# A change to a kernel

A Trainium2 kernel in Tile. Each change is traced through the code before it is run; then its result is given, and at the end why.

## The inputs

From the reference program:

~~~python
D_MODEL = 2048
BATCH = 1
SEQ = 512
DEPTH = 1
DEC_BATCH = 8
DEC_SEQ = 4
PAST_LEN = 4096
PAGE_SIZE = 128
MIX_WIDTH = D_MODEL
ATTN_WIDTH = MIX_WIDTH // 2
POOL_WIDTH = MIX_WIDTH - ATTN_WIDTH
HEAD_DIM = 64
N_HEADS_A = ATTN_WIDTH // HEAD_DIM
DILATED_CONFIGS = ((128, 1), (512, 4), (2048, 16))
MAX_WINDOW = max(w for w, _ in DILATED_CONFIGS)
BLOCK = 128
POOL_WINDOWS = (2, 4, 8, 16)
N_POOL_GROUPS = len(POOL_WINDOWS)
POOL_GROUP_DIM = POOL_WIDTH // N_POOL_GROUPS
POOL_STATE = max(POOL_WINDOWS) - 1
NUM_BUCKETS = 32
MAX_DISTANCE = MAX_WINDOW
D_FF = -(-8 * D_MODEL // (3 * 256)) * 256
IN_COLS = 3 * ATTN_WIDTH + POOL_WIDTH
EPS = 1e-6
kernel_name = "hymba_dilated_pool_decoder_step"
_drawn_inputs = setup_inputs
def setup_inputs(seed: int = 0) -> dict:
    key = jax.random.key(seed)
    ks = jax.random.split(key, 16)
    win_cache = min(MAX_WINDOW, PAST_LEN)
    nrm = jax.random.normal
    f32 = jnp.float32
    return {
        "x_prompt": nrm(ks[0], (BATCH, SEQ, D_MODEL), f32),
        "x_sample": nrm(ks[1], (DEC_BATCH, DEC_SEQ, D_MODEL), f32),
        "cache_k": nrm(ks[2], (DEPTH, DEC_BATCH, win_cache, N_HEADS_A, HEAD_DIM), f32),
        "cache_v": nrm(ks[3], (DEPTH, DEC_BATCH, win_cache, N_HEADS_A, HEAD_DIM), f32),
        "state_pool": nrm(ks[4], (DEPTH, DEC_BATCH, POOL_STATE, POOL_WIDTH), f32),
        "rel_bias": 0.5 * nrm(ks[5], (NUM_BUCKETS, N_HEADS_A), f32),
        "norm_mix": 1.0 + 0.05 * nrm(ks[6], (DEPTH, D_MODEL), f32),
        "w_in": nrm(ks[7], (DEPTH, D_MODEL, IN_COLS), f32) * D_MODEL ** -0.5,
        "w_pool": nrm(ks[8], (DEPTH, N_POOL_GROUPS, POOL_GROUP_DIM, POOL_GROUP_DIM), f32) * POOL_GROUP_DIM ** -0.5,
        "pool_scale": 1.0 + 0.05 * nrm(ks[9], (DEPTH, POOL_WIDTH), f32),
        "w_out": nrm(ks[10], (DEPTH, MIX_WIDTH, D_MODEL), f32) * MIX_WIDTH ** -0.5,
        "norm_ffn": 1.0 + 0.05 * nrm(ks[11], (DEPTH, D_MODEL), f32),
        "w_gate": nrm(ks[12], (DEPTH, D_MODEL, D_FF), f32) * D_MODEL ** -0.5,
        "w_up": nrm(ks[13], (DEPTH, D_MODEL, D_FF), f32) * D_MODEL ** -0.5,
        "w_down": nrm(ks[14], (DEPTH, D_FF, D_MODEL), f32) * D_FF ** -0.5,
        "norm_final": 1.0 + 0.05 * nrm(ks[15], (D_MODEL,), f32),
    }
def setup_inputs(seed=0):
    import zlib
    import numpy as np
    out = dict(_drawn_inputs(seed))
    spreads = {}
    factors = {}
    for name, (base, spread) in spreads.items():
        noise = np.random.default_rng([zlib.crc32(name.encode()), seed]).standard_normal(out[name].shape)
        drawn = base * np.exp(spread * noise) if base else spread * noise
        out[name] = __import__('jax').numpy.asarray(drawn.astype(out[name].dtype))
    for name, factor in factors.items():
        out[name] = (out[name] * factor).astype(out[name].dtype)
    return out
~~~

## The kernel

This version passes the check below.

~~~python
import math
from collections import deque
from contextlib import ExitStack
import numpy as np
import concourse.bass as bass
import concourse.tile as tile
from concourse import mybir
F32 = mybir.dt.float32
F32R = mybir.dt.float32r
AF = mybir.ActivationFunctionType
ALU = mybir.AluOpType
AX = mybir.AxisListType
PSUM = bass.MemoryType.PSUM
DRAM = bass.MemoryType.DRAM
P = 128
DM = 2048
KT = DM // P
SEQ = 512
DB, DT = 8, 4
NS = DB * DT
TOK = SEQ + NS
HALF = TOK // 2
H, DH = 16, 64
FF = 5632
NFF = FF // P
NB = 32
WC = 2048
EPS = 1e-6
NEG = -1.0e30
CONFIGS = ((128, 1), (512, 4), (2048, 16))
POOL_W = (2, 4, 8, 16)
PST = 15
KEYS = [i for i in range(WC - 512) if i % 16 < DT] + list(range(WC - 512, WC))
NK = len(KEYS)
NJ = NK // P
NL = NK + NS
HL = NL // 2
NK1 = HL - NS
PIECE = 2048
U_ORDER = [6, 7, 4, 5, 2, 3, 0, 1]
CHUNK = 8
def bucket(d):
    if d < NB // 2:
        return max(d, 0)
    v = np.log(np.float32(d) / np.float32(NB // 2)) / np.float32(math.log(WC / (NB // 2))) * np.float32(NB // 2)
    return min(NB // 2 + int(v), NB - 1)
def mult(d):
    return sum(1 for w, s in CONFIGS if 0 <= d <= w and d % s == 0)
def split12(x):
    m, e = np.frexp(np.float64(x))
    hi = np.ldexp(np.round(m * 4096) / 4096, e)
    return np.float32(hi), np.float32(np.float64(x) - hi)
def constants():
    c = {}
    c33 = np.zeros((NB + 1, 640), np.float32)
    for x in range(640):
        d = 511 - x
        n = mult(d)
        if n:
            c33[bucket(d), x] = 1.0
            c33[NB, x] = math.log(n)
        else:
            c33[NB, x] = NEG
    c["c33"] = c33
    boh = np.zeros((P, NL), np.float32)
    brow = np.zeros((16, NL), np.float32)
    for k in range(NL):
        for t in range(DT):
            d = WC + t - KEYS[k] if k < NK else t - (k - NK) % DT
            n = mult(d)
            if n:
                boh[t * NB + bucket(d), k] = 1.0
                brow[t, k], brow[4 + t, k] = split12(math.log(n))
            else:
                brow[t, k] = NEG
        if k >= NK:
            for b in range(DB):
                if b != (k - NK) // DT:
                    brow[8 + b, k] = NEG
    c["boh"], c["brow"] = boh, brow
    r = np.arange(P)
    rh, rb, rl, rt = r // 64, r // 8 % 8, r // 4 % 2, r % 4
    sel = np.zeros((16, P), np.float32)
    for t in range(DT):
        sel[t] = sel[4 + t] = rt == t
    for b in range(DB):
        sel[8 + b] = rb == b
    c["sel"] = sel
    c["delta"] = (r[:, None] // NB == np.arange(DT)[None]).astype(np.float32)
    vm = (rb[:, None, None] % 4 == np.arange(4)[None, :, None]) & (rl[:, None, None] == np.arange(P)[None, None] // 64)
    c["vmask"] = vm.astype(np.float32)
    c["sel64"] = ((rh * 32 + rb * 4 + rt)[:, None] == np.arange(64)[None]).astype(np.float32)
    c["rcnt"] = np.ascontiguousarray(np.broadcast_to(1.0 / np.arange(1, 17, dtype=np.float32), (P, 16)))
    c["ident"] = np.eye(P, dtype=np.float32)
    return c
class Stream:
    def __init__(self, nc, pool, units, width, ahead_dma, ahead_prep, held):
        self.nc, self.pool, self.units, self.width = nc, pool, units, width
        self.ahead_dma, self.ahead_prep, self.held = ahead_dma, ahead_prep, held
        self.nd = self.np = self.nu = 0
        self.raw, self.parts = {}, {}
    def load(self, upto):
        while self.nd < min(len(self.units), upto):
            ap = self.units[self.nd]
            t = self.pool.tile([P, self.width, P], F32, tag="raw", name="raw", bufs=self.ahead_dma)
            self.nc.sync.dma_start(t[:, :ap.shape[1]], ap)
            self.raw[self.nd] = (t, ap.shape[1])
            self.nd += 1
    def prep(self, upto):
        nc = self.nc
        bufs = self.ahead_prep + self.held
        while self.np < min(len(self.units), upto):
            self.load(self.np + 1)
            t, n = self.raw.pop(self.np)
            hi = self.pool.tile([P, self.width, P], F32R, tag="whi", name="whi", bufs=bufs)
            lo = self.pool.tile([P, self.width, P], F32R, tag="wlo", name="wlo", bufs=bufs)
            nc.scalar.activation(hi[:, :n], t[:, :n], AF.Copy)
            nc.vector.tensor_sub(lo[:, :n], t[:, :n], hi[:, :n].bitcast(F32))
            self.parts[self.np] = (hi, lo, n)
            self.np += 1
    def next(self):
        self.prep(self.nu + 1 + self.ahead_prep)
        self.load(self.np + self.ahead_dma)
        r = self.parts.pop(self.nu)
        self.nu += 1
        return r
def program(ctx, tc, a):
    nc = tc.nc
    ctx.enter_context(tc.manual_schedule())
    def pool(name, side="left", **k):
        return tc.tile_pool(name=name, bufs=1, side=side, **k)
    cst = ctx.enter_context(pool("cst"))
    dr = ctx.enter_context(tc.tile_pool(name="dr", bufs=1, space=DRAM))
    pacc = ctx.enter_context(tc.tile_pool(name="pacc", bufs=1, space=PSUM))
    dma = nc.sync.dma_start
    gains = cst.tile([P, 3, KT], F32, name="gains")
    nc.scalar.dma_start(gains, a["gains"])
    ones = cst.tile([P, P], F32, name="ones")
    nc.gpsimd.memset(ones, 1.0 / DM)
    mixd = [dr.tile([P, TOK], F32, name=f"mixd{i}") for i in range(KT)]
    x1d = [dr.tile([P, TOK], F32, name=f"x1d{i}") for i in range(KT)]
    def two(t):
        return t.rearrange("p (a b) -> p a b", a=2)
    def acc_tile():
        return pacc.tile([P, 2, 512], F32, tag="acc", name="acc", bufs=2)
    def mm3(acc, wh, wl, xh, xl, i, kt, start, stop):
        for h in range(2):
            c = slice(h * HALF, (h + 1) * HALF)
            o = acc[:, h, :HALF]
            nc.tensor.matmul(o, wh[:, i, :], xh[:, kt, c], start=start, stop=False)
            nc.tensor.matmul(o, wh[:, i, :], xl[:, kt, c], start=False, stop=False)
            nc.tensor.matmul(o, wl[:, i, :], xh[:, kt, c], start=False, stop=stop)
    def inv_rms(pool, ssum, acc, out):
        for h in range(2):
            nc.tensor.matmul(acc[:, h, :HALF], ones, ssum[:, h * HALF:(h + 1) * HALF], start=True, stop=True)
        v = pool.tile([P, TOK], F32, name="rv", tag="rv")
        s = pool.tile([P, TOK], F32, name="rs", tag="rs")
        nc.vector.tensor_scalar(two(v), acc[:, :, :HALF], EPS, None, op0=ALU.add)
        nc.scalar.activation(s, v, AF.Sqrt)
        nc.vector.reciprocal(out, s)
        nc.vector.tensor_mul(s, out, out)
        nc.vector.tensor_mul(s, s, v)
        nc.vector.tensor_scalar(s, s, -0.5, 1.5, op0=ALU.mult, op1=ALU.add)
        nc.vector.tensor_mul(out, out, s)
    UW = 4
    NU = KT // UW
    u_order = U_ORDER
    order = []
    for hp in range(8):
        order += [hp, 8 + hp, 16 + hp]
    order += [24 + ft for ft in u_order]
    col = lambda w, nt, u: w[nt][:, UW * u:UW * u + UW, :]
    units = []
    for u in range(NU):
        units += [col(a["w_in"], nt, u) for nt in order[:2]]
    for nt in order[2:]:
        units += [col(a["w_in"], nt, u) for u in range(NU)]
    for nt in range(KT):
        units += [col(a["w_out"], nt, u) for u in range(NU)]
    chunks = [(c, min(CHUNK, NFF - c)) for c in range(0, NFF, CHUNK)]
    for c, n in chunks:
        for f in range(c, c + n):
            for w in ("w_gate", "w_up"):
                units += [col(a[w], f, u) for u in range(NU)]
        for nt in range(KT):
            units += [a["w_down"][nt][:, k:k + UW, :] for k in range(c, c + n, UW)]
    pa = ExitStack()
    wpa = ctx.enter_context(pool("wpa"))
    ws = Stream(nc, wpa, units, UW, 5, 2, 2)
    hp_ = pa.enter_context(pool("hp"))
    hH = hp_.tile([P, KT, TOK], F32R, name="hH")
    hL = hp_.tile([P, KT, TOK], F32R, name="hL")
    rinv = hp_.tile([P, TOK], F32, name="rinv")
    ep = ctx.enter_context(pool("ep", side="right"))
    psx = ExitStack()
    pS = psx.enter_context(tc.tile_pool(name="pS", bufs=1, space=PSUM))
    accq, acck = acc_tile(), acc_tile()
    with pool("st", side="right") as sp:
        ssum = sp.tile([P, TOK], F32, name="ssum")
        xts = [None] * KT
        def load_x(lo, hi):
            for kt in range(lo, hi):
                xts[kt] = sp.tile([P, TOK], F32, name="xt", tag="xt", bufs=KT)
                dma(xts[kt], a["xT"][kt])
        def norm_step(kt):
            x = xts[kt]
            gcol = gains[:, 0, kt:kt + 1]
            nc.scalar.activation(hH[:, kt, :], x, AF.Copy, scale=gcol)
            nc.vector.scalar_tensor_tensor(hL[:, kt, :], x, gcol, hH[:, kt, :].bitcast(F32), op0=ALU.mult,
                                           op1=ALU.subtract)
        def square_step(kt):
            if kt == 0:
                nc.scalar.activation(ssum, xts[kt], AF.Square)
            else:
                sq = sp.tile([P, TOK], F32, name="sq", tag="sq", bufs=2)
                nc.scalar.activation(sq, xts[kt], AF.Square)
                nc.vector.tensor_add(ssum, ssum, sq)
        load_x(0, 1)
        ws.load(2)
        load_x(1, 4)
        ws.load(4)
        load_x(4, 8)
        ws.load(5)
        load_x(8, KT)
        norm_step(0)
        ws.prep(2)
        norm_step(1)
        for u in range(NU):
            wq, wk = ws.next(), ws.next()
            for i in range(UW):
                kt = UW * u + i
                if kt + 2 < KT:
                    norm_step(kt + 2)
                square_step(kt)
                for acc, w in ((accq, wq), (acck, wk)):
                    mm3(acc, w[0], w[1], hH, hL, i, kt, kt == 0, kt == KT - 1)
        racc = pS.tile([P, 2, 512], F32, tag="samp", name="racc")
        inv_rms(sp, ssum, racc, rinv)
    ra = ExitStack()
    at = ra.enter_context(pool("at", side="right"))
    pieces = []
    for g in range(4):
        for kh in range(2):
            for bl in range(4):
                pieces.append((a["ck0"] if kh == 0 else a["ck1"])[g, bl])
        for j in range(NJ):
            pieces.append(a["cv"][g, j])
    NBUF = 3
    loaded = deque()
    state = {"n": 0}
    ident = at.tile([P, P], F32, name="ident")
    rb33 = at.tile([NB + 1, H], F32, name="rb33")
    rb4 = at.tile([P, H], F32, name="rb4")
    delta = at.tile([P, DT], F32, name="delta")
    bohR = at.tile([P, NL], F32R, name="bohR")
    browR = at.tile([16, NL], F32R, name="browR")
    selR = at.tile([16, P], F32R, name="selR")
    vmask = at.tile([P, 4, P], F32, name="vmask")
    sel64 = at.tile([P, 64], F32, name="sel64")
    btH = at.tile([P, 4, P], F32R, name="btH")
    btL = at.tile([P, 4, P], F32R, name="btL")
    qz = [at.tile([P, 2, 160], F32, name=f"qz{i}") for i in range(4)]
    qd = [at.tile([P, 2, 32], F32, name=f"qd{i}") for i in range(4)]
    kn = [at.tile([P, NS], F32, name=f"kn{i}") for i in range(4)]
    vn = [at.tile([P, P], F32, name=f"vn{i}") for i in range(4)]
    pt7 = at.tile([P, P], F32, name="pt7")
    fd = dr.tile([H, P, 640], F32, name="fd")
    kvp = [None]
    def load_piece():
        n = state["n"]
        if n < len(pieces):
            src = pieces[n]
            t = kvp[0].tile([P, PIECE], F32, tag="kv", name="kv", bufs=NBUF)
            w = src.shape[1] * src.shape[2]
            v = t[:, :w].rearrange("p (c k) -> p c k", c=src.shape[1])
            dma(v, src)
            loaded.append(v)
            state["n"] = n + 1
    def setup_steps():
        for t in qz + qd + vn + [pt7]:
            nc.gpsimd.memset(t, 0.0)
        with pool("tmp", side="right") as tmp:
            nc.gpsimd.memset(rb33, 1.0)
            dma(rb33[:NB], a["rel_bias"])
            c33 = tmp.tile([NB + 1, 640], F32, name="c33")
            dma(c33, a["c33"])
            dma(ident, a["ident"])
            for t in range(DT):
                dma(rb4[t * NB:(t + 1) * NB], a["rel_bias"])
            dma(delta, a["delta"])
            boh = tmp.tile([P, NL], F32, name="boh")
            dma(boh, a["boh"])
            brow = tmp.tile([16, NL], F32, name="brow")
            dma(brow, a["brow"])
            sel = tmp.tile([16, P], F32, name="sel")
            dma(sel, a["sel"])
            dma(vmask, a["vmask"])
            dma(sel64, a["sel64"])
            yield
            f_sb = tmp.tile([H, 640], F32, name="f_sb")
            fps = pS.tile([P, 2, 512], F32, tag="samp", name="fps")
            for i in range(2):
                nc.tensor.matmul(fps[:H, i, :320], rb33, c33[:, 320 * i:320 * i + 320], start=True, stop=True)
            nc.vector.tensor_copy(f_sb.rearrange("p (a b) -> p a b", a=2), fps[:H, :, :320])
            dma(fd, f_sb[:, None, :].to_broadcast([H, P, 640]))
            yield
            rbH = tmp.tile([P, H], F32R, name="rbH")
            rbL = tmp.tile([P, H], F32R, name="rbL")
            nc.scalar.activation(rbH, rb4, AF.Copy)
            nc.vector.tensor_sub(rbL, rb4, rbH.bitcast(F32))
            nc.scalar.activation(bohR, boh, AF.Copy)
            nc.scalar.activation(browR, brow, AF.Copy)
            nc.scalar.activation(selR, sel, AF.Copy)
            yield
            for src, dst in ((rbH, btH), (rbL, btL)):
                for g in range(4):
                    for hpl in range(2):
                        for hl in range(2):
                            h = 4 * g + 2 * hpl + hl
                            o = dst[:, g, hpl * 64:hpl * 64 + 64].rearrange("p (b l t) -> p b l t", b=DB, l=2)[:, :, hl]
                            nc.vector.tensor_scalar(o, delta[:, None, :].to_broadcast([P, DB, DT]),
                                                    src[:, h:h + 1].bitcast(F32), None, op0=ALU.mult)
                    if g % 2:
                        yield
        kvp[0] = ra.enter_context(pool("kvp", side="right"))
        for _ in range(NBUF):
            load_piece()
        yield
    qT, kT, vT, spl = {}, {}, {}, {}
    def q_out(hp, acc):
        qT[hp] = ep.tile([P, TOK], F32, name="qT", tag="tA")
        nc.vector.scalar_tensor_tensor(two(qT[hp]), acc[:, :, :HALF], DH ** -0.5, two(rinv), op0=ALU.mult, op1=ALU.mult)
    def k_out(hp, acc):
        kT[hp] = ep.tile([P, TOK], F32, name="kT", tag="tB")
        nc.vector.tensor_mul(two(kT[hp]), acc[:, :, :HALF], two(rinv))
        dma(a["k"][hp], kT[hp])
    def v_out(hp, acc):
        vT[hp] = at.tile([P, TOK], F32, name="vT", tag="vT", bufs=2)
        nc.vector.tensor_mul(two(vT[hp]), acc[:, :, :HALF], two(rinv))
        dma(a["v"][hp], vT[hp])
    def spread(hp):
        q, k = qT.pop(hp), kT.pop(hp)
        p = hp % 4
        for hl in range(2):
            r = slice(64 * hl, 64 * hl + 64)
            qs = q[r, SEQ:].rearrange("p (h b t) -> p h b t", h=2, b=4)
            z = qz[p][r].rearrange("p h (b c) -> p h b c", b=4)[:, :, :, 4 * hl:4 * hl + 4]
            nc.vector.tensor_copy(z, qs)
            d = qd[p][r].rearrange("p h (b c) -> p h b c", b=4)[:, :, :, 4 * hl:4 * hl + 4]
            nc.vector.tensor_copy(d, qs)
        nc.vector.tensor_copy(kn[p], k[:, SEQ:])
        t = []
        for n, s in (("q", q), ("k", k)):
            hi = at.tile([P, SEQ], F32R, name=n + "h", tag=n + "h")
            lo = at.tile([P, SEQ], F32R, name=n + "l", tag=n + "l")
            nc.scalar.activation(hi, s[:, :SEQ], AF.Copy)
            nc.vector.tensor_sub(lo, s[:, :SEQ], hi.bitcast(F32))
            t += [hi, lo]
        spl[hp] = t
    def prompt_steps(hp):
        qh, ql, kh, kl = spl.pop(hp)
        v = vT.pop(hp)
        th = []
        for s in range(2):
            t = at.tile([P, SEQ], F32, name="th", tag=f"th{s}")
            dma(t, bass.AP(tensor=fd.tensor, offset=fd.offset + (2 * hp + s) * P * 640 + 127, ap=[[639, P], [1, SEQ]]))
            th.append(t)
        pt = pS.tile([P, 4, P], F32, tag="T", name="tps")
        for j in range(4):
            nc.tensor.transpose(pt[:, j], v[:, j * P:(j + 1) * P], ident)
        vtok = at.tile([P, 4, P], F32, name="vtok", tag="vtok")
        nc.vector.tensor_copy(vtok, pt)
        yield
        pt = pS.tile([P, 4, P], F32, tag="T", name="tps")
        nc.tensor.transpose(pt[:NS, 0], v[:, SEQ:], ident)
        nc.vector.tensor_copy(vn[hp % 4][:NS], pt[:NS, 0])
        yield
        ptt = [at.tile([P, 3, SEQ], F32, name="ptt", tag=f"ptt{s}") for s in range(2)]
        probs, sms = {}, {}
        def scores(n):
            i, s = divmod(n, 2)
            w = (i + 1) * P
            r = slice(64 * s, 64 * s + 64)
            c = slice(i * P, (i + 1) * P)
            ps = pS.tile([P, 512], F32, tag="S", name="S")
            o = ps[:, :w]
            nc.tensor.matmul(o, qh[r, c], kh[r, :w], start=True, stop=False)
            nc.tensor.matmul(o, qh[r, c], kl[r, :w], start=False, stop=False)
            nc.tensor.matmul(o, ql[r, c], kh[r, :w], start=False, stop=True)
            prob = at.tile([P, SEQ], F32, name="prob", tag="prob", bufs=3)
            sm = at.tile([P, 4], F32, name="sm", tag="sm", bufs=4)
            nc.vector.tensor_tensor_reduce(prob[:, :w], o, th[s][:, SEQ - w:], 1.0, NEG, op0=ALU.add, op1=ALU.max,
                                           accum_out=sm[:, 0:1])
            nc.vector.tensor_scalar(sm[:, 1:2], sm[:, 0:1], -1.0, None, op0=ALU.mult)
            nc.scalar.activation(prob[:, :w], prob[:, :w], AF.Exp, bias=sm[:, 1:2], accum_out=sm[:, 2:3])
            probs[n], sms[n] = prob, sm
        def scaled(n):
            w = (n // 2 + 1) * P
            sm = sms.pop(n)
            nc.vector.reciprocal(sm[:, 3:4], sm[:, 2:3])
            nc.vector.tensor_scalar(probs[n][:, :w], probs[n][:, :w], sm[:, 3:4], None, op0=ALU.mult)
        def turned(n):
            i, s = divmod(n, 2)
            prob = probs.pop(n)
            pt = pS.tile([P, 4, P], F32, tag="T", name="tps")
            for j in range(i + 1):
                nc.tensor.transpose(pt[:, j], prob[:, j * P:(j + 1) * P], ident)
            m = min(i + 1, 3)
            nc.vector.tensor_copy(ptt[s][:, :m, i * P:(i + 1) * P], pt[:, :m])
            if i == 3:
                nc.scalar.activation(ptt[s][:, 1, :P], pt[:, 3], AF.Copy)
        for n in range(10):
            if n >= 2:
                turned(n - 2)
            if n < 8:
                scores(n)
            if 1 <= n < 9:
                scaled(n - 1)
            yield
        po = pS.tile([P, 512], F32, tag="S", name="O")
        for j in range(4):
            for s in range(2):
                rhs = ptt[s][:, j, j * P:] if j < 3 else ptt[s][:, 1, :P]
                nc.tensor.matmul(po[64 * s:64 * s + 64, j * P:], vtok[:, j, 64 * s:64 * s + 64], rhs,
                                 start=(j == 0), stop=(j == 3), skip_group_check=True)
            if j % 2:
                yield
        m = at.tile([P, SEQ], F32, name="mp", tag="mp")
        nc.vector.tensor_copy(m, po)
        dma(mixd[hp][:, :SEQ], m)
        yield
    def sample_steps(g):
        ps = pS.tile([P, 2, 512], F32, tag="samp", name="SS")
        par = [(2 * g + hpl) % 4 for hpl in range(2)]
        for kh in range(2):
            o = ps[:, kh, :HL]
            ks = slice(kh * HL, (kh + 1) * HL)
            nc.tensor.matmul(o, btH[:, g], bohR[:, ks], start=True, stop=False, skip_group_check=True)
            if kh:
                for c in range(4):
                    nc.tensor.matmul(ps[32 * c:32 * c + 32, 1, NK1:HL], qd[par[c // 2]][:, c % 2],
                                     kn[par[c // 2]], start=False, stop=False, skip_group_check=True)
            for bl in range(4):
                kv = loaded.popleft()
                for c in range(4):
                    nc.tensor.matmul(ps[32 * c:32 * c + 32, kh, :kv.shape[2]],
                                     qz[par[c // 2]][:, c % 2, 32 * bl:32 * bl + 32], kv[:, c],
                                     start=False, stop=False, skip_group_check=True)
                load_piece()
                yield
            nc.tensor.matmul(o, btL[:, g], bohR[:, ks], start=False, stop=False, skip_group_check=True)
            nc.tensor.matmul(o, selR, browR[:, ks], start=False, stop=True, skip_group_check=True)
            yield
        sm = at.tile([P, 4], F32, name="sm", tag="sms", bufs=2)
        prob = at.tile([P, NL], F32, name="sprob", tag="sprob")
        nc.vector.tensor_reduce(sm[:, 0:1], ps[:, :, :HL], axis=AX.XY, op=ALU.max)
        nc.vector.tensor_scalar(sm[:, 1:2], sm[:, 0:1], -1.0, None, op0=ALU.mult)
        nc.scalar.activation(prob.rearrange("p (a b) -> p a b", a=2), ps[:, :, :HL], AF.Exp, bias=sm[:, 1:2],
                             accum_out=sm[:, 2:3])
        yield
        nc.vector.reciprocal(sm[:, 3:4], sm[:, 2:3])
        nc.vector.tensor_scalar(prob, prob, sm[:, 3:4], None, op0=ALU.mult)
        yield
        ptr = at.tile([P, NJ, P], F32, name="ptr", tag="ptr")
        for half in range(2):
            pt = pS.tile([P, 4, P], F32, tag="T", name="tps")
            for jj in range(4):
                j = 4 * half + jj
                if j < NJ:
                    nc.tensor.transpose(pt[:, jj], prob[:, j * P:(j + 1) * P], ident)
                else:
                    nc.tensor.transpose(pt[:NS, jj], prob[:, j * P:], ident)
            if half == 0:
                nc.vector.tensor_copy(ptr[:, :4], pt)
            else:
                nc.vector.tensor_copy(ptr[:, 4:], pt[:, :3])
                nc.vector.tensor_copy(pt7[:NS], pt[:NS, 3])
            yield
        pot = pS.tile([P, 2, 512], F32, tag="samp", name="SO")
        po = pot[:, 0]
        for j in range(NJ + 1):
            kv = loaded.popleft() if j < NJ else None
            for c in range(4):
                l = (ptr[:, j] if j < NJ else pt7)[:, 32 * c:32 * c + 32]
                if j < NJ:
                    r = kv.rearrange("p c (b f) -> p c b f", b=DB)[:, c // 2, 4 * (c % 2):4 * (c % 2) + 4]
                else:
                    r = vn[par[c // 2]][:, None, :].to_broadcast([P, 4, P])
                nc.tensor.matmul(po[32 * c:32 * c + 32, :].rearrange("p (b f) -> p b f", b=4), l, r,
                                 start=(j == 0), stop=(j == NJ), skip_group_check=True)
            if j < NJ:
                load_piece()
            yield
        vm = at.tile([P, 4, P], F32, name="vm", tag="vm")
        nc.vector.tensor_mul(vm, po.rearrange("p (b f) -> p b f", b=4), vmask)
        yield
        for b in range(4):
            nc.tensor.matmul(pot[:, 1, :64], vm[:, b], sel64, start=(b == 0), stop=(b == 3))
        m = at.tile([P, 64], F32, name="ms", tag="ms")
        nc.vector.tensor_copy(m, pot[:, 1, :64])
        for hpl in range(2):
            dma(mixd[2 * g + hpl][:, SEQ:], m[:, 32 * hpl:32 * hpl + 32])
        yield
    zH, zL = {}, {}
    PAD = 16
    psc = ep.tile([P, 8], F32, name="psc")
    rcnt = ep.tile([P, 16], F32, name="rcnt")
    def u_out(ft, acc):
        g, w = ft // 2, POOL_W[ft // 2]
        st = ep.tile([P, DB, PST], F32, name="st", tag="st")
        dma(st, a["state"][:, ft])
        u = ep.tile([P, PAD + TOK], F32, name="u", tag="tA")
        nc.gpsimd.memset(u[:, :PAD], 0.0)
        nc.vector.tensor_mul(two(u[:, PAD:]), acc[:, :, :HALF], two(rinv))
        dma(a["pp"][ft], u[:, PAD + SEQ - PST:PAD + SEQ])
        uc = ep.tile([P, DB, PST + DT], F32, name="uc", tag="uc")
        nc.vector.tensor_copy(uc[:, :, :PST], st)
        nc.vector.tensor_copy(uc[:, :, PST:], u[:, PAD + SEQ:].rearrange("p (b t) -> p b t", b=DB))
        dma(a["sp"][ft], uc[:, :, DT:])
        z = ep.tile([P, TOK], F32, name="z", tag="tB")
        cur, sh, lvl = u, 1, 0
        while sh < w:
            lo = PAD - (w - 2 * sh)
            nxt = ep.tile([P, PAD + SEQ], F32, name="ps", tag=f"ps{lvl % 2}")
            nc.vector.tensor_add(nxt[:, lo:], cur[:, lo:PAD + SEQ], cur[:, lo - sh:PAD + SEQ - sh])
            cur, sh, lvl = nxt, 2 * sh, lvl + 1
        nc.vector.tensor_mul(z[:, :w - 1], cur[:, PAD:PAD + w - 1], rcnt[:, :w - 1])
        nc.vector.tensor_sub(z[:, :w - 1], z[:, :w - 1], u[:, PAD:PAD + w - 1])
        nc.vector.scalar_tensor_tensor(z[:, w - 1:SEQ], cur[:, PAD + w - 1:], 1.0 / w, u[:, PAD + w - 1:PAD + SEQ],
                                       op0=ALU.mult, op1=ALU.subtract)
        cur, sh, lvl = uc, 1, 0
        while sh < w:
            lo = PST - (w - 2 * sh)
            nxt = ep.tile([P, DB, PST + DT], F32, name="ss", tag=f"ss{lvl % 2}")
            nc.vector.tensor_add(nxt[:, :, lo:], cur[:, :, lo:], cur[:, :, lo - sh:PST + DT - sh])
            cur, sh, lvl = nxt, 2 * sh, lvl + 1
        nc.vector.scalar_tensor_tensor(z[:, SEQ:].rearrange("p (b t) -> p b t", b=DB), cur[:, :, PST:], 1.0 / w,
                                       uc[:, :, PST:], op0=ALU.mult, op1=ALU.subtract)
        if ft % 2 == 0:
            zH[g] = ep.tile([P, 2, TOK], F32R, name="zH", tag="zH")
            zL[g] = ep.tile([P, 2, TOK], F32R, name="zL", tag="zL")
        nc.scalar.activation(zH[g][:, ft % 2], z, AF.Copy)
        nc.vector.tensor_sub(zL[g][:, ft % 2], z, zH[g][:, ft % 2].bitcast(F32))
    wpp = {}
    def pool_weights(g):
        raw = ep.tile([P, 2, 256], F32, name="wpr", tag="wpr")
        dma(raw, a["w_pool"][:, g])
        wH = ep.tile([P, 2, 256], F32R, name="wpH", tag="wpH")
        wL = ep.tile([P, 2, 256], F32R, name="wpL", tag="wpL")
        nc.scalar.activation(wH, raw, AF.Copy)
        nc.vector.tensor_sub(wL, raw, wH.bitcast(F32))
        wpp[g] = (wH, wL)
    def pool_out(g, psum, done):
        wH, wL = wpp.pop(g)
        for n in range(2):
            m = ep.tile([P, TOK], F32, name="pm", tag="pm")
            for h in range(2):
                o = psum[0].tile([P, 512], F32, tag="S", name="pout", bufs=psum[1])[:, :HALF]
                c = slice(h * HALF, (h + 1) * HALF)
                f = slice(n * P, (n + 1) * P)
                for i in range(2):
                    nc.tensor.matmul(o, wH[:, i, f], zH[g][:, i, c], start=(i == 0), stop=False)
                    nc.tensor.matmul(o, wH[:, i, f], zL[g][:, i, c], start=False, stop=False)
                    nc.tensor.matmul(o, wL[:, i, f], zH[g][:, i, c], start=False, stop=(i == 1))
                nc.vector.tensor_scalar(m[:, c], o, psc[:, 2 * g + n:2 * g + n + 1], None, op0=ALU.mult)
            done(8 + 2 * g + n, m)
            yield
    def project(acc):
        for u in range(NU):
            wh, wl, _ = ws.next()
            for i in range(UW):
                kt = UW * u + i
                mm3(acc, wh, wl, hH, hL, i, kt, kt == 0, kt == KT - 1)
                yield
    def run(gen, n=10 ** 6):
        for _ in range(n):
            if next(gen, 0) == 0:
                return False
        return True
    SPAN = 3 * KT
    S_FROM, S_TO = 2 * SPAN, 29 * KT
    S_STEPS, P_STEPS = 4 * 27, 16
    clock = {"d": 2 * KT, "s": 0, "p": 0}
    samples = deque()
    prompt = [setup_steps()]
    def tick(lo, hi):
        clock["d"] += 1
        d = clock["d"]
        while prompt and clock["p"] < (d - lo) * P_STEPS / (hi - lo):
            clock["p"] += 1
            if not run(prompt[0], 1):
                prompt.pop()
        while samples and clock["s"] < (d - S_FROM) * S_STEPS / (S_TO - S_FROM):
            clock["s"] += 1
            if not run(samples[0], 1):
                samples.popleft()
    q_out(0, accq)
    k_out(0, acck)
    for hp in range(8):
        for what, out in enumerate((q_out, k_out, v_out)):
            if hp == 0 and what < 2:
                continue
            acc = acc_tile()
            for _ in project(acc):
                tick(SPAN * hp + (2 * KT if hp == 0 else 0), SPAN * hp + SPAN - 2)
            out(hp, acc)
        while prompt:
            if not run(prompt[0]):
                prompt.pop()
        clock["p"] = 0
        spread(hp)
        prompt.append(prompt_steps(hp))
        if hp % 2:
            samples.append(sample_steps(hp // 2))
    dma(psc, a["pool_scale"])
    dma(rcnt, a["rcnt"])
    def finish(queue):
        while queue:
            run(queue.pop())
    def to_dram(kt, m):
        dma(mixd[kt], m)
    def mix_in(kt, t):
        nc.scalar.activation(mH[:, kt], t, AF.Copy)
        nc.vector.tensor_sub(mL[:, kt], t, mH[:, kt].bitcast(F32))
    def mix_load(kt):
        t = mp.tile([P, TOK], F32, name="mst", tag="mst", bufs=2)
        dma(t, mixd[kt])
        mix_in(kt, t)
    pb = ExitStack()
    mixes = deque()
    pools = deque()
    pp = [pS, 1]
    for n, ft in enumerate(u_order):
        if n == 6:
            finish(prompt)
            while samples:
                run(samples.popleft())
            ra.close()
            psx.close()
            mp = pb.enter_context(pool("mp", side="right"))
            mH = mp.tile([P, KT, TOK], F32R, name="mH")
            mL = mp.tile([P, KT, TOK], F32R, name="mL")
            pp[:] = [pb.enter_context(tc.tile_pool(name="pw", bufs=1, space=PSUM)), 2]
            mixes.extend(list(range(8)) + [8 + f for f in u_order[:4]])
        acc = acc_tile()
        for i, _ in enumerate(project(acc)):
            tick(8 * SPAN, 8 * SPAN + 3 * KT)
            if pools and i in (10, 12):
                run(pools[0], 1)
            if mixes and i % 2:
                mix_load(mixes.popleft())
        pools.clear()
        if n % 2 == 0:
            pool_weights(ft // 2)
        u_out(ft, acc)
        if n % 2:
            pools.append(pool_out(ft // 2, pp, to_dram if n < 4 else mix_in))
    pa.close()
    m_order = list(range(8)) + [8 + f for f in u_order]
    hp2 = ctx.enter_context(pool("hp2"))
    h2H = hp2.tile([P, KT, TOK], F32R, name="h2H")
    h2L = hp2.tile([P, KT, TOK], F32R, name="h2L")
    rinv2 = hp2.tile([P, TOK], F32, name="rinv2")
    ssum2 = hp2.tile([P, TOK], F32, name="ssum2")
    xs = {}
    def load_x2(nt):
        xs[nt] = mp.tile([P, TOK], F32, name="xr", tag="xr", bufs=2)
        dma(xs[nt], a["xT"][nt])
    load_x2(0)
    for nt in range(16):
        if nt + 1 < 16:
            load_x2(nt + 1)
        acc = acc_tile()
        for u in range(NU):
            wh, wl, _ = ws.next()
            for i in range(UW):
                j = UW * u + i
                if pools and j in (12, 13):
                    run(pools[0], 1)
                mm3(acc, wh, wl, mH, mL, i, m_order[j], j == 0, j == KT - 1)
        pools.clear()
        x1 = mp.tile([P, TOK], F32, name="x1", tag="x1", bufs=2)
        nc.vector.tensor_add(two(x1), acc[:, :, :HALF], two(xs.pop(nt)))
        gcol = gains[:, 1, nt:nt + 1]
        nc.scalar.activation(h2H[:, nt], x1, AF.Copy, scale=gcol)
        nc.vector.scalar_tensor_tensor(h2L[:, nt], x1, gcol, h2H[:, nt].bitcast(F32), op0=ALU.mult, op1=ALU.subtract)
        dma(x1d[nt], x1)
        if nt == 0:
            nc.scalar.activation(ssum2, x1, AF.Square)
        else:
            sq = mp.tile([P, TOK], F32, name="sq2", tag="sq2", bufs=2)
            nc.scalar.activation(sq, x1, AF.Square)
            nc.vector.tensor_add(ssum2, ssum2, sq)
    pb.close()
    fp = ctx.enter_context(pool("fp"))
    pac2 = ctx.enter_context(tc.tile_pool(name="pac2", bufs=1, space=PSUM))
    x2 = fp.tile([P, KT, TOK], F32, name="x2")
    for nt in range(16):
        dma(x2[:, nt], x1d[nt])
    ssum3 = fp.tile([P, TOK], F32, name="ssum3")
    gH = fp.tile([P, CHUNK, TOK], F32R, name="gH")
    gL = fp.tile([P, CHUNK, TOK], F32R, name="gL")
    flip = [0]
    def acc4():
        flip[0] ^= 1
        if flip[0]:
            return pac2.tile([P, 2, 512], F32, tag="acc2", name="acc2", bufs=2)
        return acc_tile()
    for ci, (c0, n) in enumerate(chunks):
        for f in range(n):
            ag, au = acc4(), acc4()
            for wi, acc in enumerate((ag, au)):
                for u in range(NU):
                    wh, wl, _ = ws.next()
                    for i in range(UW):
                        kt = UW * u + i
                        mm3(acc, wh, wl, h2H, h2L, i, kt, kt == 0, kt == KT - 1)
                if ci == 0 and f == 0 and wi == 0:
                    inv_rms(fp, ssum2, acc4(), rinv2)
            t1 = fp.tile([P, TOK], F32, name="t1", tag="t1")
            t2 = fp.tile([P, TOK], F32, name="t2", tag="t2")
            nc.vector.tensor_mul(two(t1), ag[:, :, :HALF], two(rinv2))
            nc.scalar.activation(t1, t1, AF.Silu)
            nc.vector.tensor_mul(two(t2), au[:, :, :HALF], two(rinv2))
            nc.vector.tensor_mul(t1, t1, t2)
            nc.scalar.activation(gH[:, f], t1, AF.Copy)
            nc.vector.tensor_sub(gL[:, f], t1, gH[:, f].bitcast(F32))
        last = ci == len(chunks) - 1
        for nt in range(16):
            acc = acc4()
            for u in range(n // UW):
                wh, wl, _ = ws.next()
                for i in range(UW):
                    k = UW * u + i
                    mm3(acc, wh, wl, gH, gL, i, k, k == 0, k == n - 1)
            nc.vector.tensor_add(two(x2[:, nt]), acc[:, :, :HALF], two(x2[:, nt]))
            if last:
                if nt == 0:
                    nc.scalar.activation(ssum3, x2[:, nt], AF.Square)
                else:
                    sq = fp.tile([P, TOK], F32, name="t2", tag="t2")
                    nc.scalar.activation(sq, x2[:, nt], AF.Square)
                    nc.vector.tensor_add(ssum3, ssum3, sq)
    racc = acc4()
    inv_rms(fp, ssum3, racc, rinv2)
    for nt in range(16):
        nc.vector.scalar_tensor_tensor(x2[:, nt], x2[:, nt], gains[:, 2, nt:nt + 1], rinv2, op0=ALU.mult,
                                       op1=ALU.mult)
        nc.sync.dma_start(a["y"][nt], x2[:, nt])
def kernel(**inputs):
    import concourse.bacc as bacc
    from concourse.bass_utils import run_bass_kernel_spmd
    i = {k: np.asarray(v) for k, v in inputs.items()}
    con = np.ascontiguousarray
    def tiles(w):
        k, n = w.shape
        return con(w.reshape(k // P, P, n // P, P).transpose(2, 1, 0, 3))
    x = np.concatenate([i["x_prompt"][0], i["x_sample"].reshape(NS, DM)], 0)
    ins = constants()
    ins["xT"] = con(x.T.reshape(KT, P, TOK))
    ins["w_in"] = tiles(i["w_in"][0])
    wo = i["w_out"][0].reshape(KT, P, DM)
    ins["w_out"] = tiles(wo[list(range(8)) + [8 + f for f in U_ORDER]].reshape(DM, DM))
    ins["w_gate"] = tiles(i["w_gate"][0])
    ins["w_up"] = tiles(i["w_up"][0])
    ins["w_down"] = tiles(i["w_down"][0])
    ins["w_pool"] = con(i["w_pool"][0].reshape(4, 2, P, 256).transpose(2, 0, 1, 3))
    ins["pool_scale"] = con(i["pool_scale"][0].reshape(8, P).T)
    g = np.stack([i["norm_mix"][0], i["norm_ffn"][0], i["norm_final"]])
    ins["gains"] = con(g.reshape(3, KT, P).transpose(2, 0, 1))
    ins["rel_bias"] = con(i["rel_bias"])
    ins["state"] = con(i["state_pool"][0].reshape(DB, PST, 8, P).transpose(3, 2, 0, 1))
    ck = i["cache_k"][0][:, KEYS].reshape(2, 4, NK, 4, 2, P)
    ck = ck.transpose(3, 1, 5, 4, 0, 2).reshape(4, 4, P, 4, NK)
    ins["ck0"], ins["ck1"] = con(ck[..., :HL]), con(ck[..., HL:])
    cv = i["cache_v"][0][:, KEYS].reshape(DB, NJ, P, 4, 2, P)
    ins["cv"] = con(cv.transpose(3, 1, 2, 4, 0, 5)).reshape(4, NJ, P, 2, DB * P)
    outs = {"y": (KT, P, TOK), "k": (8, P, TOK), "v": (8, P, TOK), "pp": (8, P, PST), "sp": (8, P, DB, PST)}
    nc = bacc.Bacc("TRN2", target_bir_lowering=False, num_devices=1, dynamic_dma_scratch_size=1024)
    a = {n: nc.dram_tensor(n, v.shape, mybir.dt.from_np(v.dtype), kind="ExternalInput").ap() for n, v in ins.items()}
    for n, s in outs.items():
        a[n] = nc.dram_tensor(n, s, F32, kind="ExternalOutput").ap()
    with tile.TileContext(nc) as tc, ExitStack() as ctx:
        program(ctx, tc, a)
    res = run_bass_kernel_spmd(nc, [ins], core_ids=[0]).results[0]
    y = res["y"].reshape(DM, TOK).T
    k = res["k"].reshape(H * DH, TOK).T
    v = res["v"].reshape(H * DH, TOK).T
    pp = res["pp"].reshape(8 * P, PST).T
    sp = res["sp"].reshape(8 * P, DB, PST).transpose(1, 2, 0)
    return (con(y[:SEQ])[None], con(y[SEQ:]).reshape(DB, DT, DM),
            con(k[:SEQ]).reshape(1, 1, SEQ, H, DH), con(v[:SEQ]).reshape(1, 1, SEQ, H, DH), con(pp)[None, None],
            con(k[SEQ:]).reshape(1, DB, DT, H, DH), con(v[SEQ:]).reshape(1, DB, DT, H, DH), con(sp)[None])
~~~

## The check

Each version is built for the chip and then run in the instruction-level simulator with its race detector on. The run must end, and the outputs must be finite and agree with the reference within bounds. A version can fail by a data race, a semaphore race, a deadlock, NaN or inf, wrong values, a read of memory that it has not written, or a refusal by the build. The simulator fills memory that was never written with NaN and refuses most reads of bytes that still belong to an earlier tile. Tile gives a tile its slot at its first write; tiles of one tag take their slots in the order in which the code first writes them, while other ready work may be reordered; a deadlock over slots is found when the kernel is built.

## Change 1, to the kernel above

~~~diff
--- before.py
+++ after.py
@@ -137,6 +137,7 @@
     nc.scalar.dma_start(gains, a["gains"])
     ones = cst.tile([P, P], F32, name="ones")
     nc.gpsimd.memset(ones, 1.0 / DM)
+    fd = dr.tile([H, P, 640], F32, name="fd")
     mixd = [dr.tile([P, TOK], F32, name=f"mixd{i}") for i in range(KT)]
     x1d = [dr.tile([P, TOK], F32, name=f"x1d{i}") for i in range(KT)]
     def two(t):
@@ -150,12 +151,13 @@
             nc.tensor.matmul(o, wh[:, i, :], xh[:, kt, c], start=start, stop=False)
             nc.tensor.matmul(o, wh[:, i, :], xl[:, kt, c], start=False, stop=False)
             nc.tensor.matmul(o, wl[:, i, :], xh[:, kt, c], start=False, stop=stop)
-    def inv_rms(pool, ssum, acc, out):
-        for h in range(2):
-            nc.tensor.matmul(acc[:, h, :HALF], ones, ssum[:, h * HALF:(h + 1) * HALF], start=True, stop=True)
+    def inv_rms(pool, ssum, banks, out):
         v = pool.tile([P, TOK], F32, name="rv", tag="rv")
         s = pool.tile([P, TOK], F32, name="rs", tag="rs")
-        nc.vector.tensor_scalar(two(v), acc[:, :, :HALF], EPS, None, op0=ALU.add)
+        for h in range(2):
+            c = slice(h * HALF, (h + 1) * HALF)
+            nc.tensor.matmul(banks[h][:, :HALF], ones, ssum[:, c], start=True, stop=True)
+            nc.vector.tensor_scalar(v[:, c], banks[h][:, :HALF], EPS, None, op0=ALU.add)
         nc.scalar.activation(s, v, AF.Sqrt)
         nc.vector.reciprocal(out, s)
         nc.vector.tensor_mul(s, out, out)
@@ -196,6 +198,15 @@
     pS = psx.enter_context(tc.tile_pool(name="pS", bufs=1, space=PSUM))
     accq, acck = acc_tile(), acc_tile()
     with pool("st", side="right") as sp:
+        rb33 = sp.tile([NB + 1, H], F32, name="rb33")
+        nc.gpsimd.memset(rb33, 1.0)
+        nc.scalar.dma_start(rb33[:NB], a["rel_bias"])
+        c33 = sp.tile([NB + 1, 640], F32, name="c33")
+        nc.scalar.dma_start(c33, a["c33"])
+        f_sb = sp.tile([H, 640], F32, name="f_sb")
+        fps = pS.tile([P, 2, 512], F32, tag="samp", name="fps")
+        for i in range(2):
+            nc.tensor.matmul(fps[:H, i, :320], rb33, c33[:, 320 * i:320 * i + 320], start=True, stop=True)
         ssum = sp.tile([P, TOK], F32, name="ssum")
         xts = [None] * KT
         def load_x(lo, hi):
@@ -222,6 +233,8 @@
         load_x(4, 8)
         ws.load(5)
         load_x(8, KT)
+        nc.vector.tensor_copy(f_sb.rearrange("p (a b) -> p a b", a=2), fps[:H, :, :320])
+        dma(fd, f_sb[:, None, :].to_broadcast([H, P, 640]))
         norm_step(0)
         ws.prep(2)
         norm_step(1)
@@ -234,8 +247,7 @@
                 square_step(kt)
                 for acc, w in ((accq, wq), (acck, wk)):
                     mm3(acc, w[0], w[1], hH, hL, i, kt, kt == 0, kt == KT - 1)
-        racc = pS.tile([P, 2, 512], F32, tag="samp", name="racc")
-        inv_rms(sp, ssum, racc, rinv)
+        inv_rms(sp, ssum, [pS.tile([P, 512], F32, tag=t, name="racc") for t in "ST"], rinv)
     ra = ExitStack()
     at = ra.enter_context(pool("at", side="right"))
     pieces = []
@@ -249,7 +261,6 @@
     loaded = deque()
     state = {"n": 0}
     ident = at.tile([P, P], F32, name="ident")
-    rb33 = at.tile([NB + 1, H], F32, name="rb33")
     rb4 = at.tile([P, H], F32, name="rb4")
     delta = at.tile([P, DT], F32, name="delta")
     bohR = at.tile([P, NL], F32R, name="bohR")
@@ -264,7 +275,6 @@
     kn = [at.tile([P, NS], F32, name=f"kn{i}") for i in range(4)]
     vn = [at.tile([P, P], F32, name=f"vn{i}") for i in range(4)]
     pt7 = at.tile([P, P], F32, name="pt7")
-    fd = dr.tile([H, P, 640], F32, name="fd")
     kvp = [None]
     def load_piece():
         n = state["n"]
@@ -280,10 +290,6 @@
         for t in qz + qd + vn + [pt7]:
             nc.gpsimd.memset(t, 0.0)
         with pool("tmp", side="right") as tmp:
-            nc.gpsimd.memset(rb33, 1.0)
-            dma(rb33[:NB], a["rel_bias"])
-            c33 = tmp.tile([NB + 1, 640], F32, name="c33")
-            dma(c33, a["c33"])
             dma(ident, a["ident"])
             for t in range(DT):
                 dma(rb4[t * NB:(t + 1) * NB], a["rel_bias"])
@@ -296,13 +302,6 @@
             dma(sel, a["sel"])
             dma(vmask, a["vmask"])
             dma(sel64, a["sel64"])
-            yield
-            f_sb = tmp.tile([H, 640], F32, name="f_sb")
-            fps = pS.tile([P, 2, 512], F32, tag="samp", name="fps")
-            for i in range(2):
-                nc.tensor.matmul(fps[:H, i, :320], rb33, c33[:, 320 * i:320 * i + 320], start=True, stop=True)
-            nc.vector.tensor_copy(f_sb.rearrange("p (a b) -> p a b", a=2), fps[:H, :, :320])
-            dma(fd, f_sb[:, None, :].to_broadcast([H, P, 640]))
             yield
             rbH = tmp.tile([P, H], F32R, name="rbH")
             rbL = tmp.tile([P, H], F32R, name="rbL")
@@ -447,7 +446,7 @@
                                      qz[par[c // 2]][:, c % 2, 32 * bl:32 * bl + 32], kv[:, c],
                                      start=False, stop=False, skip_group_check=True)
                 load_piece()
-                yield
+                yield 1
             nc.tensor.matmul(o, btL[:, g], bohR[:, ks], start=False, stop=False, skip_group_check=True)
             nc.tensor.matmul(o, selR, browR[:, ks], start=False, stop=True, skip_group_check=True)
             yield
@@ -490,7 +489,7 @@
                                  start=(j == 0), stop=(j == NJ), skip_group_check=True)
             if j < NJ:
                 load_piece()
-            yield
+            yield 1
         vm = at.tile([P, 4, P], F32, name="vm", tag="vm")
         nc.vector.tensor_mul(vm, po.rearrange("p (b f) -> p b f", b=4), vmask)
         yield
@@ -513,10 +512,12 @@
         nc.gpsimd.memset(u[:, :PAD], 0.0)
         nc.vector.tensor_mul(two(u[:, PAD:]), acc[:, :, :HALF], two(rinv))
         dma(a["pp"][ft], u[:, PAD + SEQ - PST:PAD + SEQ])
+        yield
         uc = ep.tile([P, DB, PST + DT], F32, name="uc", tag="uc")
         nc.vector.tensor_copy(uc[:, :, :PST], st)
         nc.vector.tensor_copy(uc[:, :, PST:], u[:, PAD + SEQ:].rearrange("p (b t) -> p b t", b=DB))
         dma(a["sp"][ft], uc[:, :, DT:])
+        yield
         z = ep.tile([P, TOK], F32, name="z", tag="tB")
         cur, sh, lvl = u, 1, 0
         while sh < w:
@@ -524,10 +525,12 @@
             nxt = ep.tile([P, PAD + SEQ], F32, name="ps", tag=f"ps{lvl % 2}")
             nc.vector.tensor_add(nxt[:, lo:], cur[:, lo:PAD + SEQ], cur[:, lo - sh:PAD + SEQ - sh])
             cur, sh, lvl = nxt, 2 * sh, lvl + 1
+            yield
         nc.vector.tensor_mul(z[:, :w - 1], cur[:, PAD:PAD + w - 1], rcnt[:, :w - 1])
         nc.vector.tensor_sub(z[:, :w - 1], z[:, :w - 1], u[:, PAD:PAD + w - 1])
         nc.vector.scalar_tensor_tensor(z[:, w - 1:SEQ], cur[:, PAD + w - 1:], 1.0 / w, u[:, PAD + w - 1:PAD + SEQ],
                                        op0=ALU.mult, op1=ALU.subtract)
+        yield
         cur, sh, lvl = uc, 1, 0
         while sh < w:
             lo = PST - (w - 2 * sh)
@@ -536,6 +539,7 @@
             cur, sh, lvl = nxt, 2 * sh, lvl + 1
         nc.vector.scalar_tensor_tensor(z[:, SEQ:].rearrange("p (b t) -> p b t", b=DB), cur[:, :, PST:], 1.0 / w,
                                        uc[:, :, PST:], op0=ALU.mult, op1=ALU.subtract)
+        yield
         if ft % 2 == 0:
             zH[g] = ep.tile([P, 2, TOK], F32R, name="zH", tag="zH")
             zL[g] = ep.tile([P, 2, TOK], F32R, name="zL", tag="zL")
@@ -555,7 +559,7 @@
         for n in range(2):
             m = ep.tile([P, TOK], F32, name="pm", tag="pm")
             for h in range(2):
-                o = psum[0].tile([P, 512], F32, tag="S", name="pout", bufs=psum[1])[:, :HALF]
+                o = psum[0].tile([P, 512], F32, tag="T", name="pout", bufs=psum[1])[:, :HALF]
                 c = slice(h * HALF, (h + 1) * HALF)
                 f = slice(n * P, (n + 1) * P)
                 for i in range(2):
@@ -573,13 +577,18 @@
                 mm3(acc, wh, wl, hH, hL, i, kt, kt == 0, kt == KT - 1)
                 yield
     def run(gen, n=10 ** 6):
+        r = 0
         for _ in range(n):
-            if next(gen, 0) == 0:
-                return False
-        return True
+            r = next(gen, -1)
+            if r == -1:
+                return -1
+        return r or 0
+    def finish(queue):
+        while queue:
+            run(queue.pop())
     SPAN = 3 * KT
     S_FROM, S_TO = 2 * SPAN, 29 * KT
-    S_STEPS, P_STEPS = 4 * 27, 16
+    S_STEPS, P_STEPS = 4 * 16, 16
     clock = {"d": 2 * KT, "s": 0, "p": 0}
     samples = deque()
     prompt = [setup_steps()]
@@ -588,25 +597,27 @@
         d = clock["d"]
         while prompt and clock["p"] < (d - lo) * P_STEPS / (hi - lo):
             clock["p"] += 1
-            if not run(prompt[0], 1):
+            if run(prompt[0], 1) < 0:
                 prompt.pop()
         while samples and clock["s"] < (d - S_FROM) * S_STEPS / (S_TO - S_FROM):
+            r = run(samples[0], 1)
+            if r < 0:
+                samples.popleft()
+            elif r == 0:
+                break
             clock["s"] += 1
-            if not run(samples[0], 1):
-                samples.popleft()
-    q_out(0, accq)
-    k_out(0, acck)
     for hp in range(8):
         for what, out in enumerate((q_out, k_out, v_out)):
             if hp == 0 and what < 2:
                 continue
-            acc = acc_tile()
+            acc = acc_tile() if hp else pS.tile([P, 2, 512], F32, tag="samp", name="acc0")
             for _ in project(acc):
                 tick(SPAN * hp + (2 * KT if hp == 0 else 0), SPAN * hp + SPAN - 2)
+            if hp == 0:
+                q_out(0, accq)
+                k_out(0, acck)
             out(hp, acc)
-        while prompt:
-            if not run(prompt[0]):
-                prompt.pop()
+        finish(prompt)
         clock["p"] = 0
         spread(hp)
         prompt.append(prompt_steps(hp))
@@ -614,18 +625,18 @@
             samples.append(sample_steps(hp // 2))
     dma(psc, a["pool_scale"])
     dma(rcnt, a["rcnt"])
-    def finish(queue):
-        while queue:
-            run(queue.pop())
     def to_dram(kt, m):
         dma(mixd[kt], m)
     def mix_in(kt, t):
         nc.scalar.activation(mH[:, kt], t, AF.Copy)
         nc.vector.tensor_sub(mL[:, kt], t, mH[:, kt].bitcast(F32))
-    def mix_load(kt):
-        t = mp.tile([P, TOK], F32, name="mst", tag="mst", bufs=2)
-        dma(t, mixd[kt])
-        mix_in(kt, t)
+    staged = deque()
+    def mix_load():
+        if mixes:
+            kt = mixes.popleft()
+            t = mp.tile([P, TOK], F32, name="mst", tag="mst", bufs=4)
+            dma(t, mixd[kt])
+            staged.append((kt, t))
     pb = ExitStack()
     mixes = deque()
     pools = deque()
@@ -642,17 +653,20 @@
             mL = mp.tile([P, KT, TOK], F32R, name="mL")
             pp[:] = [pb.enter_context(tc.tile_pool(name="pw", bufs=1, space=PSUM)), 2]
             mixes.extend(list(range(8)) + [8 + f for f in u_order[:4]])
+            for _ in range(4):
+                mix_load()
         acc = acc_tile()
         for i, _ in enumerate(project(acc)):
             tick(8 * SPAN, 8 * SPAN + 3 * KT)
-            if pools and i in (10, 12):
-                run(pools[0], 1)
-            if mixes and i % 2:
-                mix_load(mixes.popleft())
-        pools.clear()
+            if pools and run(pools[0], 1) < 0:
+                pools.popleft()
+            if staged and i % 2 and (n > 6 or i > 5):
+                mix_in(*staged.popleft())
+                mix_load()
         if n % 2 == 0:
             pool_weights(ft // 2)
-        u_out(ft, acc)
+        pools.append(u_out(ft, acc))
+        run(pools[0], 1)
         if n % 2:
             pools.append(pool_out(ft // 2, pp, to_dram if n < 4 else mix_in))
     pa.close()
@@ -675,10 +689,9 @@
             wh, wl, _ = ws.next()
             for i in range(UW):
                 j = UW * u + i
-                if pools and j in (12, 13):
-                    run(pools[0], 1)
+                if pools and run(pools[0], 1) < 0:
+                    pools.popleft()
                 mm3(acc, wh, wl, mH, mL, i, m_order[j], j == 0, j == KT - 1)
-        pools.clear()
         x1 = mp.tile([P, TOK], F32, name="x1", tag="x1", bufs=2)
         nc.vector.tensor_add(two(x1), acc[:, :, :HALF], two(xs.pop(nt)))
         gcol = gains[:, 1, nt:nt + 1]
@@ -716,7 +729,8 @@
                         kt = UW * u + i
                         mm3(acc, wh, wl, h2H, h2L, i, kt, kt == 0, kt == KT - 1)
                 if ci == 0 and f == 0 and wi == 0:
-                    inv_rms(fp, ssum2, acc4(), rinv2)
+                    racc = acc4()
+                    inv_rms(fp, ssum2, (racc[:, 0], racc[:, 1]), rinv2)
             t1 = fp.tile([P, TOK], F32, name="t1", tag="t1")
             t2 = fp.tile([P, TOK], F32, name="t2", tag="t2")
             nc.vector.tensor_mul(two(t1), ag[:, :, :HALF], two(rinv2))
@@ -742,7 +756,7 @@
                     nc.scalar.activation(sq, x2[:, nt], AF.Square)
                     nc.vector.tensor_add(ssum3, ssum3, sq)
     racc = acc4()
-    inv_rms(fp, ssum3, racc, rinv2)
+    inv_rms(fp, ssum3, (racc[:, 0], racc[:, 1]), rinv2)
     for nt in range(16):
         nc.vector.scalar_tensor_tensor(x2[:, nt], x2[:, nt], gains[:, 2, nt:nt + 1], rinv2, op0=ALU.mult,
                                        op1=ALU.mult)
~~~

### Trace

1. Hunks in order.
   - `fd` is created first in the DRAM pool.
   - `inv_rms` takes two banks and works per half.
   - `rb33`, `c33`, `f_sb` move to `sp`; the `fps` matmuls (tag `samp`) go to the start; the copy and the `fd` DMA follow `load_x(8, KT)`.
   - The first `racc` becomes two one-bank tiles, tags `S` and `T`.
   - The old `rb33`/`fd`/`fps` code leaves `setup_steps`, with one yield.
   - `yield 1` marks 16 sample steps per group.
   - `u_out` becomes a generator.
   - `pool_out` uses tag `T`.
   - `run` returns -1/0/1; `finish` moves up; `S_STEPS` is 64.
   - `tick` breaks on 0. `q_out(0)` and `k_out(0)` move after the first V projection, which uses `acc0` in `samp`.
   - `mix_load` is split by `staged`, with `mst` bufs 4.
   - `pools` is drained one step per k-tile, also in the `w_out` loop.
   - Later `inv_rms` calls pass `racc[:, 0], racc[:, 1]`.

2. Early bias table. `memset(rb33, 1.0)` writes 33 partitions, then the scalar-queue DMA overwrites rows 0..31; row 32 keeps 1.0 for the log-count row. `c33` is fully loaded. `fps[:H, i, :320]` is written by two start/stop matmuls, one per bank, and the copy reads exactly those columns. Could the sync queue block itself at the `fd` DMA? It waits on the copy, then on matmuls fed by the scalar queue and GpSimd; none needs a later sync DMA. The 16 `xt` tiles have 16 slots and the 5 raw weight loads have 5, so everything before it issues freely.

3. `fd` readers. `prompt_steps` builds its access from `fd.tensor` and `fd.offset`; shape and stride 640 are unchanged, and the write is now traced earlier than before. `f_sb` bytes later pass to `at`; the DMA reading them is a traced accessor that the release depends on.

4. PSUM count. `acc` is 2 x 2 banks, `samp` 2, `S` 1, `T` 1: 8. The two `racc` tiles are read by `tensor_scalar` inside `inv_rms`. Each half is written and read through the same bank, and v's halves 0..271 and 272..543 cover all of it. For later calls `racc[:, h][:, :HALF]` is the same region as before.

5. First V projection. `accq` and `acck` hold both `acc` slots, so `acc0` takes `samp` after `fps` was copied. Setup now allocates no PSUM. After the projection `q_out`, `k_out`, `v_out` read all three; `acc_tile()` of hp=1 is written after those reads, and the first `SS` comes after `v_out(0)`. No circular slot wait appears. `spread(0)` still finds `qT[0]`, `kT[0]`.

6. Generator protocol. A plain yield gives None; `None == -1` is false and `r or 0` gives 0. `yield 1` gives 1, exhaustion gives -1. `finish` runs to exhaustion. `tick` on 0 breaks without raising `s`, so no endless loop.

7. Sample timing, since `qz`, `qd`, `kn`, `vn` are reused modulo 4. Is a group still unread when `spread` overwrites it? The quota is (d-96)*64/368, one per 5.75 ticks. A group costs 16 ones plus one for exhaustion: 17. Group 0 is queued at d=96 and ends near 96+16*5.75 = 188; `spread(4)` runs at d=240. Group 1 is queued at 192 and ends near 96+33*5.75 = 286; `spread(6)` is at d=336. Groups 2 and 3 have no later overwriter. Zero steps cost a tick each, eight or so per group, mostly inside the gaps, so the margins of about 50 ticks hold.

8. The opposite side: `vn` must be written before group use. `prompt_steps(1)` writes `vn[1]` in its second step, just after d=96; group 0 reads it at j=7, around d=180. Group 3 is queued at 384 with `prompt_steps(7)`; its j=7 lies near 475, or after `finish(prompt)` at n=6, which precedes the sample drain. The order holds.

9. Tag `T`. Prompt and sample `tps` tiles are written and copied out within one step, without a yield between. `pool_out`'s `o` is likewise used up in a step. Tile `O` on `S` spans yields, and `pool_out` no longer asks for `S`, so pool steps may fall in that span. The slot wait always points at earlier code.

10. `pools` drain. `u_out` has 4+L yields and an ending; one step is run at once, leaving 4+L. `pool_out` takes 3. With L=4 that is 11, below the 16 steps of a projection. So `pools` is empty when `u_out` is appended and `pools[0]` is that `u_out`. The first step reads `acc` and `rinv`, so `pa.close()` after n=7 cuts off nothing still needed. `pool_weights` and the `zH`/`zL`, `tA`, `tB`, `uc` tags are reallocated only after the previous work was traced: ft even allocates `zH` during the next projection, ft odd fills slot 1, then `pool_out` reads both.

11. Across n=6. Pending are `u_out(3)` and `pool_out(1)`. `psum[0]` is evaluated lazily, hence the new `pw` pool with 2 slots, and `mix_in` finds `mH` already made. 6+3 = 9 steps fit. After n=7, 5+3 = 8 steps run at j=0..7 of nt=0, filling `mH[:, 8]` and `[:, 9]`, read at j=14, 15.

12. Staged loads. Twelve entries: 0..7, 14, 15, 12, 13. Four are loaded at n=6; `to_dram` for g=3 ran in n=2 and for g=2 in n=4, and prompt/sample stores were finished, so every `mixd` is written earlier and Tile orders the DRAM read. `mix_in` runs at n=6 for i=7,9,11,13,15 (5) and at n=7 for eight odd i: 13 chances for 12. At most 4 `mst` tiles are live, matching bufs 4. With 8..11 from `mix_in`, all 16 slices of `mH`/`mL` are filled before use.

13. Space. `mst` adds 4352 bytes: `mp` is 69632+8704+13056 = 91392. With cst 704, `wpa` 26624, `hp2` 73984 and `ep` about 28064 that is 220768. The passing attention phase needs 97760 (`at` and `kvp`) plus 704+26624+71808+28064, i.e. 224960, above this. That phase loses `rb33` now. The start phase sums to about 178080. `tmp` shrinks.

14. Engine rules. Scalar-queue DMAs into SBUF are plain fp32 copies; GpSimd only touches SBUF; each vector op on PSUM has one PSUM tensor input. Matmul outputs of 272 or 320 fp32 stay inside a bank. Nothing here breaks a limit.

15. Weighing. No fault was found. The riskiest access is the late reading of `qz`/`vn` by the re-paced samples; `S_STEPS, P_STEPS = 4 * 16, 16` together with 17 counts per group closes it with group 0 ending near 188 before 240. Next is the deferred `u_out`, closed by 11 steps against 16. The forecast is a pass, with leftover doubt on pool order and slot handling.

Verdict before the run: it passes the check (chance of passing: 90 in 100).

### Result

The version passed the check.

## Why change 1 passed

A near version deadlocked:

~~~text
DeadlockException: Deadlock detected!
Tile u_5839 (needed by I-5840, InstMemset from kernel.py::512) is waiting for a slot of tag 'tA' of pool 'ep' (bufs=1); all of that tag's slots are held by u_5645.
Tile pout_5545 (needed by I-5546, InstMatmult from kernel.py::566) is waiting for a slot of tag 'S' of pool 'pS' (bufs=1); all of that tag's slots are held by O_5483.
If the tiles on a line above must be live at the same time, raise bufs= for their tag or give some of them another tag.
  line 797, in kernel: with tile.TileContext(nc) as tc, ExitStack() as ctx:
~~~

From that version to this one:

~~~diff
--- before.py
+++ after.py
@@ -560,5 +560,5 @@
             m = ep.tile([P, TOK], F32, name="pm", tag="pm")
             for h in range(2):
-                o = psum[0].tile([P, 512], F32, tag="S", name="pout", bufs=psum[1])[:, :HALF]
+                o = psum[0].tile([P, 512], F32, tag="T", name="pout", bufs=psum[1])[:, :HALF]
                 c = slice(h * HALF, (h + 1) * HALF)
                 f = slice(n * P, (n + 1) * P)
~~~

The place that could break is `pool_out`, which now steps on every k-tile from `if pools and run(pools[0], 1) < 0:`. For head pair 7, `prompt_steps` opens `O` on tag `S` at d = 421 and copies it out at d = 427, with two yields between. In projection n = 2 those are i = 4 and i = 10. The leftover `u_out` of ft = 7 takes eight steps, so `pool_out` first asks for a bank at i = 8, while `O` is live.

The line `tag="T"` keeps this right: every `tps` tile on `T` is filled and copied before its generator yields.

The near version had `tag="S"`. Its message says `pout_5545` waits for `S`, held by `O_5483`. The last `O` matmuls are written at i = 7, before the `pout` matmul of i = 8, but `nc.vector.tensor_copy(m, po)` is written at i = 10, after it, so under `manual_schedule()` the release likely sits behind the wait. The wait of `u_5839` on `u_5645` is likely a consequence.

The kernel before the change also used `S`, but in the projections ran `pool_out` only at `i in (10, 12)`, after `tick` had closed `O` at i = 10. The deciding rule comes from the message (one slot per tag, bufs=1) and the code's order.

The trace in hindsight. The forecast was right. Step 9 decided it: `O` spans yields and `pool_out` no longer asks for `S`. It did not count the overlap, which is i = 8 and 9 inside i = 4 to 10. The recount confirms 17 counts per sample group, 11 pool steps against 16, 13 chances for 12 staged tiles, 8 PSUM banks, and 220768 bytes against 224960. Step 15 called the `qz`/`vn` reuse the riskiest access; the near run shows the tag of `pout` was the place with no spare room. The result settles the doubt on pool order and slots for the build and the simulator; on a chip it is not run.

To carry over. When a change steps one generator more often between another's yields, list the one-slot PSUM tiles each holds across a yield, and check by counting steps that the other does not ask for the same tag in that span.
